# A change to a kernel

A Trainium2 kernel in raw Bass. Each change is traced through the code before it is run; then its result is given, and at the end why.

## The inputs

From the reference program:

~~~python
D_MODEL = 1024
BATCH = 1
SEQ = 256
DEPTH = 2
DEC_BATCH = 8
DEC_SEQ = 4
PAST_LEN = 2048
PAGE_SIZE = 128
N_AB_LAYERS = (DEPTH + 1) // 2
N_C_LAYERS = DEPTH // 2
H_A = 8
N_A = 64
C_A = H_A * N_A
W_LORA = 64
A_LORA = 64
G_LORA = 128
A_SHIFT_COLS = 3 * C_A + W_LORA + A_LORA + G_LORA
RWKV_GN_EPS = 64e-5
H_B = 4
DK_B = 128
DV_B = 128
C_B = H_B * DV_B
RET_CHUNK = 128
ROPE_THETA = 10000.0
RET_GN_EPS = 1e-5
AB_COLS = A_SHIFT_COLS + 2 * H_B * DK_B + 2 * C_B
H_C = 8
DK_C = 128
DV_C = 128
C_C = H_C * DV_C
CONV_W = 4
GDN_CHUNK = 64
N_QKV_C = 2 * H_C * DK_C + C_C
C_COLS = N_QKV_C + 2 * H_C + C_C
D_FF = 2816
LN_EPS = 1e-5
DEEPNORM_ALPHA = (2 * DEPTH) ** 0.25
DEEPNORM_BETA = (8 * DEPTH) ** -0.25
kernel_name = 'rwkv7_retnet_gdn_macaron_deepnorm_step'
~~~

The reference program's inputs, by name, type and shape:

~~~text
x_prompt: float32 [1, 256, 1024]
x_sample: float32 [8, 4, 1024]
state_rwkv_shift: float32 [1, 8, 1792]
state_rwkv: float32 [1, 8, 8, 64, 64]
state_ret: float32 [1, 8, 4, 128, 128]
state_gdn_conv: float32 [1, 8, 3, 3072]
state_gdn: float32 [1, 8, 8, 128, 128]
ln_g: float32 [2, 3, 1024]
ln_b: float32 [2, 3, 1024]
ffn_w_gate: float32 [2, 2, 1024, 2816]
ffn_w_up: float32 [2, 2, 1024, 2816]
ffn_w_down: float32 [2, 2, 2816, 1024]
ab_w_in: float32 [1, 1024, 3840]
ab_w_out: float32 [1, 1024, 1024]
rwkv_mu: float32 [1, 1792]
rwkv_w0: float32 [1, 512]
rwkv_w2: float32 [1, 64, 512]
rwkv_a0: float32 [1, 512]
rwkv_a2: float32 [1, 64, 512]
rwkv_g2: float32 [1, 128, 512]
rwkv_k_k: float32 [1, 512]
rwkv_k_a: float32 [1, 512]
rwkv_r_k: float32 [1, 8, 64]
rwkv_gn_g: float32 [1, 512]
rwkv_gn_b: float32 [1, 512]
ret_gn_g: float32 [1, 512]
ret_gn_b: float32 [1, 512]
gdn_w_in: float32 [1, 1024, 4112]
gdn_conv_w: float32 [1, 4, 3072]
gdn_A_log: float32 [1, 8]
gdn_dt_bias: float32 [1, 8]
gdn_norm_g: float32 [1, 128]
gdn_w_out: float32 [1, 1024, 1024]
~~~

## The kernel

This version passes the check below. Parts that the changes do not touch are left out, as marked.

~~~python
from contextlib import ExitStack
import numpy as np
import concourse.bass as bass
from concourse import mybir
F32 = mybir.dt.float32
F32R = mybir.dt.float32r
ALU = mybir.AluOpType
ACT = mybir.ActivationFunctionType
P = 128
D = 1024
DT = D // P
SEQ, DB, DS = 256, 8, 4
# ... lines 13 to 20 left out
CH = 64
LEVELS = 6
HA, HB, HC = 8, 4, 8
ZA, ZB = 14, 16
QKV = 24
# ... lines 26 to 80 left out
    half = np.linspace(0.0, 1.0, 64, dtype=f)
# ... lines 82 to 120 left out
def plan_jobs():
    jobs = []
# ... lines 123 to 129 left out
    jobs.extend((k, t) for k in ("lora_w", "lora_a", "gate") for t in range(4))
# ... lines 131 to 138 left out
        jobs.extend((k, j, c) for k in ("OH", "QG") for c in range(2))
    jobs.extend(("chain", c, e) for c in range(1, 4) for e in range(2))
    jobs.extend(("OS", q, e) for q in range(2) for e in range(2))
    jobs.extend([("sgram", 0), ("sgram", 1), ("sMV", 0), ("sY", 0), ("sP", 0), ("sP", 1), ("sXT", 0), ("sX", 0),
                 ("sU", 0), ("sO", 0)])
    jobs.extend(("sS", t) for t in range(4))
    jobs.extend((k, t) for k in ("gnm", "gnv") for t in range(4))
    jobs.extend(("rot", t) for t in range(8))
    jobs.extend([("rkn", 0), ("rkn", 1), ("rkn", 2), ("rQ", 0), ("rvn", 0), ("rvn", 1), ("rQ", 1), ("rvn", 2),
                 ("ratt", 0), ("rQ", 2), ("ratt", 1), ("rQ", 3), ("rsatt", 0), ("rS", 0), ("rS", 1)])
    jobs.extend([("rO", 0), ("rO", 1), ("rgm", 0), ("rO", 2), ("rgm", 1), ("rgv", 0), ("rO", 3), ("rgm", 2),
                 ("rgv", 1), ("rgm", 3), ("rgv", 2), ("rgv", 3)])
    jobs.extend(("rsS", h, q) for h in range(4) for q in range(2))
    norm(1)
    norm(2)
    norm(3)
# ... lines 155 to 167 stand in the diff
        jobs.extend([[], [], [("dsU", 1)], [("dsT", 1)]][ck])
        jobs.extend(("dU", ck, e) for e in range(2))
# ... lines 170 to 177 stand in the diff
    return {k: n for n, k in enumerate(jobs)}
JOBS = plan_jobs()
def bank_of(key):
    return JOBS[key] % JOB_BANKS
# ... lines 182 to 225 left out
G_C, G_ZG, G_RAW, G_ACC, G_CIN = 0, 6912, 9216, 16776, 17400
G_COUT, G_L2, G_SQ = 18000, 19200, 23808
G_BATCH, G_PAD, G_XV, G_XK, G_KD, G_SMALL = 9216, 15360, 17664, 19712, 21760, 23808
def delta_kernel(nc, a):
    ctx = ExitStack()
    with ctx:
# ... lines 232 to 234 left out
        def sem(name):
            if name not in _sems:
                _sems[name] = ctx.enter_context(nc.semaphore(name))
            return _sems[name]
# ... lines 239 to 288 left out
        def full(key):
            return filled[bank_of(key)], uses_before(key) + 1
        def empty(key):
            return drained[bank_of(key)], uses_before(key)
        def out(key):
            return drained[bank_of(key)], uses_before(key) + 1
        def stage_read(eng, stage):
            kind, n, u0, use = TABLE[stage]
            for b in range(4):
                mine = sum(1 for k in range(n) if k % 4 == b and (kind != "down" or k % 2 == 0))
                if mine:
                    eng.wait_ge(bank_free[b], use[b] + mine)
# ... lines 301 to 353 left out
        def half(c):
            return slice(CH * c, CH * c + CH)
        def chunk(j, c):
            return slice(P * j + CH * c, P * j + CH * c + CH)
        def wide8(name):
            return bc(C(name), 1, 8)
# ... lines 360 to 371 left out
        def ab_tensor(pe, env):
            start, stage = env["start"], env["stage"]
            def fin(ins, key):
                ins.then_inc(filled[bank_of(key)], 1)
# ... lines 376 to 435 left out
            for j in range(2):
# ... lines 437 to 440 left out
                pe.wait_ge(*out(("gram", j, 1, 1)))
# ... lines 442 to 520 left out
            J2 = slice(SEQ, T)
# ... lines 522 to 594 left out
            def by_token(key, t0, j):
                bank = start((key, j))
                for h in range(4):
                    mm = pe.transpose(bank[0:P if j < 2 else NS, h * P:(h + 1) * P], b_z[:, t0 + h, tok(j)], C("ident"))
                fin(mm, (key, j))
# ... lines 600 to 726 left out
        def ab_scalar(act, env):
            link = env["link"]
            def jb(key, w=512):
                return jobb[bank_of(key)][:, 0:w]
            def copy(key, dst, src, scale=1.0):
                nc.scalar.activation(dst, src, ACT.Copy, scale=scale).then_inc(drained[bank_of(key)], 1)
            def rows_in(i, j, u0, use):
# ... lines 734 to 759 left out
                elif k == 10:
                    nc.scalar.activation(m(A_TB, 1152), m(A_TB, 1152), ACT.Exp, scale=-0.5).then_inc(sem("knorm"), 1)
                elif k == 11:
                    act.wait_ge(sem("cums"), 1)
                    nc.scalar.activation(m(A_EIN, 1152), m(A_CUM, 1152), ACT.Exp).then_inc(sem("ein"), 1)
                elif k == 12:
                    nc.scalar.activation(m(A_LD, 1152), m(A_LD, 1152), ACT.Exp).then_inc(sem("eld"), 1)
            env["stage"]("za", rows_in)
            act.wait_ge(sem("ein"), 1)
            nc.scalar.activation(m(A_CUM, 1152), m(A_CUM, 1152), ACT.Exp, scale=-1.0).then_inc(sem("ecum"), 1)
            nc.scalar.activation(m(A_EE, 1152), m(A_EE, 1152), ACT.Exp).then_inc(sem("exps"), 1)
# ... lines 771 to 813 left out
            def between_zb(i, j, u0, use):
# ... lines 815 to 824 left out
                elif k == 2:
                    act.wait_ge(*out(("gnv", 3)))
                    nc.scalar.activation(a_rs, a_rs, ACT.Exp, scale=-0.5).then_inc(sem("gn_rstd"), 1)
# ... lines 828 to 860 left out
            nc.scalar.activation(r[:, 0:1152], r[:, 0:1152], ACT.Exp, scale=-0.5).then_inc(sem("rg_rstd"), 1)
# ... lines 862 to 876 left out
        def ab_vector(dve, env):
            link = env["link"]
            V = nc.vector
            def jb(key, w=512):
                return jobb[bank_of(key)][:, 0:w]
            def read(ins, key):
                ins.then_inc(drained[bank_of(key)], 1)
            def shift(i, j, u0, use):
# ... lines 885 to 917 left out
                elif k == 10:
# ... lines 919 to 923 left out
                    V.tensor_tensor(es, cs[:, :, :, DS - 1:DS].to_broadcast([P, 4, DB, DS]), cs,
                                    ALU.subtract).then_inc(sem("cums"), 1)
# ... lines 926 to 954 left out
            for j in range(2):
# ... lines 956 to 962 left out
                dve.wait_ge(*out(("gram", j, 0, 1)))
                dve.wait_ge(*out(("gram", j, 1, 1)))
                link(V.tensor_tensor(TT[j], AT[j][:, :, 0:CH], wide8("levc0"), ALU.mult))
                V.tensor_tensor(TT[j], wide8("idc"), TT[j], ALU.subtract).then_inc(sem("tt0"), 1)
# ... lines 967 to 1149 left out
        def invert_vector(dve, tag, tm, tt):
            for l in range(1, LEVELS):
                last = l == LEVELS - 1
                name, dst = ("XT", tt) if last else ("X", tm)
                for j in range(2):
                    for c in range(2):
                        key = (name, tag, j, c, l)
                        dve.wait_ge(*full(key))
                        nc.vector.tensor_tensor(dst[j][half(c)], dst[j][half(c)], jobb[bank_of(key)][half(c)].rearrange(
                            "p (h t) -> p h t", h=8), ALU.subtract).then_inc(drained[bank_of(key)], 1)
# ... lines 1160 to 1165 left out
        def ab_pool(pool, env):
            link = env["link"]
            G = nc.gpsimd
# ... lines 1169 to 1181 left out
            G.tensor_tensor(a_z[:, 4:8, :], a_k1, a_z[:, 4:8, :], ALU.mult).then_inc(sem("k_scaled"), 1)
# ... lines 1183 to 1189 left out
            G.tensor_tensor(kr[:, :, 1, :], a_z[:, 0:4, :], a_ein, ALU.mult).then_inc(sem("rp"), 1)
            stage_read(pool, "za")
            G.tensor_copy(a_lc, a_zp[:, :, SEQ:ZPW:5]).then_inc(sem("last_rows"), 1)
# ... lines 1193 to 1196 left out
            G.tensor_tensor(m(A_A, 1152), m(A_A, 1152), m(A_EE, 1152), ALU.mult).then_inc(sem("operands_pool"), 1)
# ... lines 1198 to 1213 left out
            G.tensor_tensor(s_a, lt, bc(C("lev1", NROW)[:, 0:NS], 1, 8), ALU.mult).then_inc(sem("s_masked"), 1)
# ... lines 1215 to 1227 left out
            for t in range(8):
                pool.wait_ge(*full(("rot", t)))
                G.tensor_tensor(b_z[:, t, :], b_z[:, t, :], C("cos"), ALU.mult).then_inc(sem("cosine"), 1)
            pool.wait_ge(sem("gn_done"), 4)
            G.tensor_tensor(m(A_GATE, 1152), m(A_LD, 1152), m(A_GATE, 1152), ALU.mult).then_inc(sem("y_rwkv"), 1)
# ... lines 1233 to 1245 left out
        def invert_pool(pool, tag, at_, am):
            for l in range(1, LEVELS):
                for j in range(2):
                    if l > 1:
                        pool.wait_ge(*full(("Y", tag, j, 1, l - 1)))
                    else:
                        for e in range(2):
                            pool.wait_ge(*out(("gram", j, e, 1)))
                    nc.gpsimd.tensor_tensor(am[j], at_[j][:, :, 0:CH], wide8(f"levc{l}"),
                                            ALU.mult).then_inc(sem("masked"), 1)
        g_c = m(G_C, QKV, T)
        g_kq = m(G_C, 2, 8, T)
# ... lines 1258 to 1264 left out
        g_gb = r[:].rearrange("p (h t) -> p h t", h=HC)
        g_aq, g_tm, g_lt, g_ym, g_am, g_tt = ([m(G_BATCH + 1024 * i + 512 * j, 8, CH) for j in range(2)]
                                              for i in range(6))
        g_aq4, g_lt4, g_dif = (m(G_BATCH + 1024 * i, 4, 4, CH) for i in (0, 2, 4))
# ... lines 1269 to 1271 left out
        g_xv, g_kd = m(G_XV, 4, 4, P), m(G_KD, 4, 4, P)
# ... lines 1273 to 1277 left out
        q_e, q_aq, q_a, q_tt, q_tm, q_xv, q_kd = (m(G_SMALL + 256 * i, 2, P) for i in range(7))
        q_am, q_u, q_y, q_o, q_rms = q_e, q_e, q_a, q_a, m(G_SMALL + 1280, HC, NS)
        q_ks, q_vs = (s0_space[:, at:at + 256].rearrange("p (h t) -> p h t", h=HC) for at in (4096, 4352))
# ... lines 1281 to 1294 left out
        J2 = slice(SEQ, T)
        QRT = [slice(32 * i, 32 * i + 32) for i in range(4)]
        def ch_of(ck):
            return slice(CH * ck, CH * ck + CH)
        def hs(q):
            return slice(4 * q, 4 * q + 4)
        def gdn_tensor(pe, env):
            start, stage = env["start"], env["stage"]
            def fin(ins, key):
                ins.then_inc(filled[bank_of(key)], 1)
# ... lines 1305 to 1338 left out
            def l2_sums(k):
                for t in (2 * k - 2, 2 * k - 1):
                    if t < 0:
                        continue
                    pe.wait_ge(sem("qk_sq"), t + 1)
# ... lines 1344 to 1350 stand in the diff
                    for e in range(2):
# ... lines 1352 to 1366 stand in the diff
                for g in range(2):
                    for x_ in range(2):
                        at = 256 * g + P * x_
                        mm = pe.matmul(bank[:, at:at + P], q_ksr[:, P * g:P * g + P],
                                       g_kq[:, x_, hs(g), J2], start=True, stop=True)
                fin(mm, ("dsgram", 0))
# ... lines 1373 to 1386 left out
            def to_channels(g):
                bank = start(("dsT", g))
                pe.wait_ge(*out(("dsO", g)))
# ... lines 1390 to 1405 left out
            def head_norms(n):
                pe.wait_ge(sem("o_sq"), (1, 2, 3, 5, 4)[n])
                src = g_c[:, 0:HC, ch_of(n) if n < 4 else J2]
                bank = start(("dnrm", n))
                fin(pe.matmul(bank[:, 0:512 if n < 4 else SEQ], C("ones"), src, start=True, stop=True), ("dnrm", n))
            for l in range(1, LEVELS):
                for j in range(2):
                    banks = [start(("Y", "d", j, e, l)) for e in range(2)]
                    pe.wait_ge(sem("g_masked"), step_count(j, l))
                    if l == 1:
                        pe.wait_ge(sem("g_t0"), j + 1)
                    else:
                        for e in range(2):
                            pe.wait_ge(*out(("X", "d", j, e, l - 1)))
                    for i in range(8):
                        mms = [pe.matmul(banks[e][half(e), i * CH:i * CH + CH], g_am[j][half(e), i, :],
# ... lines 1422 to 1431 stand in the diff
                    bank = start(("dsvk", 0))
                    for n in range(4):
                        src = (q_vsr, q_ksr)[n // 2][:, P * (n % 2):P * (n % 2) + P]
# ... lines 1435 to 1441 stand in the diff
                    if l > 1:
                        pe.wait_ge(sem("g_flipped"), step_count(j, l - 1))
                    for e in range(2):
                        pe.wait_ge(*out(("Y", "d", j, e, l)))
                    for i in range(8):
                        mms = [pe.matmul(banks[e][half(e), i * CH:i * CH + CH], g_tt[j][half(e), i, :],
                                         g_ym[j][half(e), i, :], start=True, stop=True) for e in range(2)]
                    for e in range(2):
# ... lines 1450 to 1457 stand in the diff
                    for g in range(2):
                        mm = pe.matmul(bank[:, g * P:(g + 1) * P], q_am[:, g, :], q_tm[:, g, :], start=True, stop=True)
                    fin(mm, ("dsY", 0))
                elif l == 3:
                    bank = start(("dsXT", 0))
                    pe.wait_ge(*out(("dsY", 0)))
                    for g in range(2):
                        mm = pe.matmul(bank[:, g * P:(g + 1) * P], q_tt[:, g, :], q_y[:, g, :], start=True, stop=True)
                    fin(mm, ("dsXT", 0))
                elif l == 5:
                    small("dsO", 0, q_aq, q_u, ("dsU", 0))
# ... lines 1469 to 1472 left out
            for ck in range(4):
# ... lines 1474 to 1498 left out
                if ck == 0:
                    pe.wait_ge(sem("g_tb"), 2)
                    pe.wait_ge(*out(("dvn", 0)))
# ... lines 1502 to 1515 left out
                pe.wait_ge(*out(("dkn", ck)))
                pe.wait_ge(sem("g_aq"), 1)
                for hp in range(4):
                    mms = [pe.matmul(kbank[e][:, hp * P:(hp + 1) * P], g_kd[half(e), ck, hp, :], uv[half(e), hp, :],
# ... lines 1520 to 1522 left out
                for hp in range(4):
                    mms = [pe.matmul(gemm[e][:, hp * CH:(hp + 1) * CH], uv[half(e), hp, :],
                                     g_aq4[half(e), hp, ck, :], start=ck == 0, stop=ck == 0 or hp == 3)
# ... lines 1526 to 1529 left out
                    state_products(1)
                elif ck < 3:
                    update_round(2 * ck - 1)
# ... lines 1533 to 1540 stand in the diff
                pe.wait_ge(sem(f"round_free{e}"), 4)
            stage("gdo", 6)
        def gdn_scalar(act, env):
            link = env["link"]
            def jb(key, w=512):
                return jobb[bank_of(key)][:, 0:w]
            def done(ins, key):
                ins.then_inc(drained[bank_of(key)], 1)
            def copy(key, dst, src, scale=1.0):
                done(nc.scalar.activation(dst, src, ACT.Copy, scale=scale), key)
# ... lines 1551 to 1556 left out
            def conv_out(k, slot):
                act.wait_ge(sem("conv"), k * 4 + 4)
                nc.scalar.activation(g_c[:, k, 0:SEQ], g_acc[:, slot, 0:SEQ], ACT.Silu)
                nc.scalar.activation(g_c[:, k, SEQ:T].rearrange("p (b s) -> p b s", s=DS), acc_sample(slot),
                                     ACT.Silu).then_inc(sem("conv_out"), 1)
            def conv_in(k0, behind):
                def consume(i, j, u0, use):
# ... lines 1564 to 1569 left out
                    if k0 or not isinstance(i, int) or i or j:
                        conv_out(i * 4 + (k0 + j - 1), (j - 1) % 2)
# ... lines 1572 to 1574 left out
            def decays(k):
# ... lines 1576 to 1578 left out
                copy(key, g_gb[:, h, :], jb(key, T))
            def squares(k):
                for t in (2 * k, 2 * k + 1):
                    act.wait_ge(sem("conv_out"), t + 1)
# ... lines 1583 to 1588 stand in the diff
                nc.scalar.activation(g_zg[:, k, :], gemm[j][:, 0:T], ACT.Copy).then_inc(bank_free[j], 1)
                if k in (0, 1):
                    act.wait_ge(*out(("dl2", 8 * k + 7)))
                    nc.scalar.activation(g_l2[k], g_l2[k], ACT.Ln).then_inc(sem("qk_ln"), 1)
# ... lines 1593 to 1604 stand in the diff
            def from_state(g):
                key = ("dsX", g)
                act.wait_ge(*full(key))
                nc.scalar.activation(q_o[:, g, :], jb(key)[:, P:2 * P], ACT.Copy, scale=q_tok[:, 3, g:g + 1]
                                     ).then_inc(sem("q_os"), 1)
            def to_channels(g):
                key = ("dsT", g)
                act.wait_ge(*full(key))
                copy(key, g_out[:, hs(g), J2], jb(key, P).rearrange("p (h t) -> p h t", h=4))
            def logs(n):
                key = ("dnrm", n)
                act.wait_ge(*full(key))
                dst, w = (g_rms[:, n], 512) if n < 4 else (q_rms, SEQ)
                done(nc.scalar.activation(dst, jb(key, w).rearrange("p (h t) -> p h t", h=HC), ACT.Ln,
                                          bias=C("eps")[:, 4:5], scale=1.0 / P), key)
            env["stage"]("ba", beta)
            stage_read(act, "ba")
            link(nc.scalar.activation(rows_e, rows_g, ACT.Abs))
            link(nc.scalar.activation(rows_e, rows_e, ACT.Exp, scale=-1.0))
            nc.scalar.activation(par[R32, PCOLS["alog"][0]:PCOLS["alog"][0] + 1], pc("alog", 0, R32), ACT.Exp)
            nc.scalar.activation(rows_e, rows_e, ACT.Ln, bias=C("eps", R32)[:, 5:6]).then_inc(sem("soft"), 1)
            env["stage"]("qk", conv_in(0, decays))
            env["stage"]("v", conv_in(16, squares))
            conv_out(QKV - 1, (QKV - 1) % 2)
            act.wait_ge(*out(("gtok", 0)))
            nc.scalar.activation(g_tok[:, 2], g_tok[:, 2], ACT.Exp)
            act.wait_ge(*out(("gtok4", 0)))
            nc.scalar.activation(q_tok[:, 3, :], q_tok[:, 1, :], ACT.Exp)
            nc.scalar.activation(q_tok[:, 2, :], q_tok[:, 2, :], ACT.Exp).then_inc(sem("tok_exp"), 1)
            env["stage"]("zg", gate)
            for hp in range(4):
# ... lines 1636 to 1657 stand in the diff
                elif l == 4:
                    key = ("dsvk", 0)
                    act.wait_ge(*full(key))
                    for n, (dst, col) in enumerate(((q_xv, 0), (q_kd, 2))):
                        for g in range(2):
                            at = (2 * n + g) * P
                            ins = nc.scalar.activation(dst[:, g, :], jb(key)[:, at:at + P], ACT.Copy,
                                                       scale=q_tok[:, col, g:g + 1])
# ... lines 1666 to 1670 left out
            for ck in range(4):
# ... lines 1672 to 1685 left out
                else:
                    if ck == 3:
                        to_channels(1)
                        act.wait_ge(*out(("dsT", 1)))
                        nc.scalar.activation(g_c[:, 0:HC, J2], g_out[:, :, J2], ACT.Square).then_inc(sem("o_sq"), 1)
# ... lines 1691 to 1697 left out
                for e in range(2):
                    nc.scalar.activation(g_out[:, e::2, ch_of(ck)], gemm[e][:, 0:SEQ].rearrange("p (h t) -> p h t", h=4),
                                         ACT.Copy, scale=pc("ng")).then_inc(sem(f"o_free{e}"), 1)
            logs(4)
            logs(3)
            act.wait_ge(*out(("dnrm", 3)))
            nc.scalar.activation(q_rms, q_rms, ACT.Exp, scale=-0.5)
            nc.scalar.activation(g_rms, g_rms, ACT.Exp, scale=-0.5).then_inc(sem("rms"), 1)
            act.wait_ge(sem("gdn_s_stored0"), 64)
            for d in range(DT):
                act.wait_ge(sem("y_gdn"), d // 4 + 1)
                nc.scalar.activation(xhi[:, d, :], g_c[:, 16 + d, :], ACT.Copy).then_inc(x_hi, 1)
# ... lines 1710 to 1713 left out
        def gdn_vector(dve, env):
            link = env["link"]
            V = nc.vector
            def jb(key, w=512):
                return jobb[bank_of(key)][:, 0:w]
# ... lines 1719 to 1722 left out
            def conv(k0, behind):
                def consume(i, j, u0, use):
                    k = i * 4 + (k0 + j)
                    dve.wait_ge(bank_free[j], i + (use[j] + 1))
                    wait_count(dve, sem("conv_out"), i * 4 + (k0 + j - 1))
# ... lines 1728 to 1759 left out
            for lo, hi, n in ((0, SEQ, CH), (SEQ, T, DS)):
                a_ = rows_g[:, lo:hi].rearrange("p (c s) -> p c s", s=n)
                o_ = rows_e[:, lo:hi].rearrange("p (c s) -> p c s", s=n)
                V.tensor_tensor(o_, a_[:, :, n - 1:n].to_broadcast([HC, (hi - lo) // n, n]), a_,
                                ALU.subtract).then_inc(sem("rows"), 1)
            dve.wait_ge(sem("rows"), 2)
            for n, src in enumerate((rows_b, rows_g, rows_e)):
                rows = slice(0, HC) if n == 0 else R32
                own = C("sel8", rows).rearrange("p (h c) -> p h c", h=HC)[:, :, 0:NS]
                V.tensor_tensor(q_rows[n], bc(src[:, J2], 1, HC), own, ALU.mult).then_inc(sem("rows4"), 1)
            env["stage"]("qk", conv(0, None))
# ... lines 1771 to 1777 left out
            env["stage"]("v", conv(16, l2_max))
            l2_max(8)
            l2_max(9)
            V.tensor_copy(g_cout[:, :, 0:3], g_raw[:, :, SEQ:SEQ + 3])
# ... lines 1782 to 1790 stand in the diff
                    for e in range(2):
                        V.tensor_tensor(g_dif[half(e)], g_gb[half(e), e::2, 0:SEQ].rearrange(
                            "p h (c t) -> p h c t", c=4), bc(g_tok[half(e), 1], 3, CH), ALU.subtract
                                        ).then_inc(sem("g_sub"), 1)
# ... lines 1795 to 1830 stand in the diff
                src = jb(key).rearrange("p (g x t) -> p g x t", g=2, x=2)
                dve.wait_ge(sem("g_dexp"), 3)
                for g in range(2):
                    V.scalar_tensor_tensor(out=q_a[:, g, :], in0=src[:, g, 1, :], scalar=q_tok[:, 0, g:g + 1],
                                           in1=q_e[:, g, :], op0=ALU.mult, op1=ALU.mult).then_inc(sem("q_a"), 1)
# ... lines 1836 to 1840 left out
                link(V.tensor_tensor(q_tt, bc(C("ident"), 1, 2), q_tt, ALU.subtract))
# ... lines 1842 to 1859 left out
            def into_states(y):
                for h in range(4):
                    key = ("dsS", 1, y, h)
                    dve.wait_ge(*full(key))
                    dve.wait_ge(sem("s0_scaled"), 4 + h + 1)
                    o = g_s0[4 + h][:, 4 * y:4 * y + 4, :]
                    read(V.tensor_tensor(o, o, jb(key).rearrange("p (b v) -> p b v", b=4), ALU.add), key)
# ... lines 1867 to 1910 left out
            for ck in range(4):
                if ck > 0:
                    key = ("dKS", ck)
                    dve.wait_ge(*full(key))
                    dve.wait_ge(*out(("dvn", ck)))
# ... lines 1916 to 1937 left out
                elif ck == 3:
                    dve.wait_ge(*out(("dsT", 1)))
                    dve.wait_ge(sem("gated"), 1)
                    dve.wait_ge(sem("o_sq"), 4)
# ... lines 1942 to 1949 stand in the diff
            V.tensor_tensor(g_out[:, :, J2], g_out[:, :, J2], q_rms, ALU.mult).then_inc(sem("o_normed"), 1)
            for q in range(2):
                o = g_out[:, hs(q), 0:SEQ].rearrange("p h (c t) -> p h c t", c=4)
                V.tensor_tensor(o, o, m(G_XV, 4, HC, CH).rearrange("p c h t -> p h c t")[:, hs(q)], ALU.mult
# ... lines 1954 to 1959 stand in the diff
            G = nc.gpsimd
            stage_read(pool, "down2")
            pool.dma_start(g_cin, a["conv_in"]).then_inc(sem("conv_in"), 16)
            G.memset(g_raw[:, :, 0:3], 0.0)
            pool.wait_ge(sem("conv_in"), 16)
            G.tensor_copy(g_raw[:, :, 3 + SEQ:PADW].rearrange("p k (b s) -> p k b s", s=7)[:, :, :, 0:3],
                          g_cin).then_inc(sem("conv_pad"), 1)
            pool.wait_ge(sem("conv_rows"), 1)
            pool.dma_start(a["conv_out"], g_cout).then_inc(sem("conv_stored"), 16)
# ... lines 1969 to 1971 left out
            def pads(g, k_):
                for x_, src in enumerate((k_, g_c[:, hs(g), J2])):
                    ins = G.tensor_copy(q_pad[:, x_].rearrange("p h (b i) -> p h b i", i=36)[:, :, :, 0:DS],
                                        src.rearrange("p h (b i) -> p h b i", i=DS))
                ins.then_inc(sem("q_padded"), 1)
            pool.wait_ge(sem("conv_out"), QKV)
            link(G.memset(q_pad, 0.0))
            for j in range(2):
                pool.wait_ge(sem("g_dexp"), j + 1)
                G.tensor_tensor(g_lt4[:, 2 * j:2 * j + 2], m(G_BATCH + 3072, 4, 4, CH)[:, 2 * j:2 * j + 2],
                                bc(g_tok[:, 0, 2 * j:2 * j + 2, :], 3, CH), ALU.mult).then_inc(sem("g_weighed"), 1)
                G.tensor_tensor(g_aq[j], g_ym[j], bc(C("upc")[:, CH:2 * CH], 1, 8), ALU.mult
# ... lines 1984 to 1994 stand in the diff
                pool.wait_ge(sem("g_eg"), 1)
                G.tensor_copy(g_egc[:, :, 0:4], g_gb[:, :, CH - 1:SEQ:CH])
                link(G.tensor_copy(g_egc[:, :, 4:12], g_gb[:, :, SEQ + DS - 1:T:DS]))
                for h in (6, 7):
                    pool.dma_start(g_s0[h], a["gdn_in"][:, h]).then_inc(sem("gdn_in1"), 16)
            def gate(n):
# ... lines 2001 to 2003 left out
                o = g_out[:, :, ch_of(n)]
                G.tensor_tensor(o, o, g_zg[:, :, ch_of(n)], ALU.mult).then_inc(sem("o_gated"), 1)
            for l in range(1, LEVELS):
                for j in range(2):
# ... lines 2008 to 2010 left out
                    else:
                        pool.wait_ge(sem("g_l"), 2 * j + 2)
                    G.tensor_tensor(g_am[j], g_lt[j], wide8(f"lowc{l}"), ALU.mult).then_inc(sem("g_masked"), 1)
                if l == 1:
                    sample_inputs()
                else:
                    q = l - 2
                    if l == 4:
                        for ck in range(4):
                            pool.wait_ge(*full(("dkn", ck)))
                    o = g_c[:, 4 * q:4 * q + 4, 0:SEQ]
                    G.tensor_tensor(o, o, g_gb[:, hs(q % 2), 0:SEQ], ALU.mult).then_inc(sem("q_scaled"), 1)
            pool.wait_ge(*full(("dsX", 0)))
            pads(1, q_ks[:, 4:8, :])
            for h in range(4):
                G.tensor_tensor(g_s0[h], g_s0[h], bc(g_egc[:, h, 4:12], 2, P), ALU.mult).then_inc(sem("s0_scaled"), 1)
# ... lines 2027 to 2103 left out
        def split_lo(dve, i, c, w):
            dve.wait_ge(hi_ready, i * 4 + (c + 1))
            nc.vector.tensor_tensor(wlo[c % SPL][:, 0:w], raw[c % RAW][:, 0:w],
                                    whi[c % SPL][:, 0:w].bitcast(F32), ALU.subtract).then_inc(lo_ready, 1)
        @block.tensor
        def _(pe):
            at = [0]
            def start(key):
                assert JOBS[key] == at[0], (key, at[0])
                at[0] += 1
                wait_count(pe, *empty(key))
                return jobb[bank_of(key)]
            def stage(name, version, behind=None, late=None):
                kind, n, u0, use = TABLE[name]
                w_ = T if late is None else TX
                if late is not None:
                    var_bank = start(("var", late))
                    k_ = sorted(LATE_SCALE).index(late) + 1
                def body(i, j):
                    pe.wait_ge(lo_ready, i * 4 + (u0 + j + 1))
                    s = (u0 + j) % SPL
                    if kind == "down":
                        bank, parts, f0 = gemm[j - j % 2], 11, 11 * (j % 2)
                        hi, lo = hhi, hlo
                    else:
                        bank, parts, f0 = gemm[j], 8, 0
                        hi, lo = xhi_all, xlo_all
                    first_unit = isinstance(i, int) and i == 0 and j == 0
                    if first_unit and late is not None:
                        pe.wait_ge(sem("bias_hi"), k_)
                        pe.wait_ge(sem("bias_lo"), k_)
                    if kind == "down" and isinstance(i, int) and i == 0 and j < 2:
                        pe.wait_ge(hid_lo, FT * version + 11 * (j + 1))
                    if kind != "down" or j % 2 == 0:
                        wait_count(pe, bank_free[j], i + use[j])
                    for q in range(parts):
                        w = slice(q * P, (q + 1) * P)
                        first = q == 0 and f0 == 0
                        last = q == parts - 1 and (kind != "down" or j % 2 == 1)
                        if first_unit and kind != "down":
                            pe.wait_ge(x_hi, DT * version + q + 1)
                        pe.matmul(bank[:, 0:w_], whi[s][:, w], hi[:, f0 + q, 0:w_], start=first, stop=False)
                        pe.matmul(bank[:, 0:w_], wlo[s][:, w], hi[:, f0 + q, 0:w_], start=False, stop=False)
                        if first_unit and kind != "down":
                            pe.wait_ge(x_lo[q % 2], DT // 2 * version + q // 2 + 1)
                        mm = pe.matmul(bank[:, 0:w_], whi[s][:, w], lo[:, f0 + q, 0:w_], start=False, stop=last)
                        if first_unit and late is not None:
                            pe.wait_ge(sem("squared"), DT * late + q + 1)
                            sq = pe.matmul(var_bank[:, 0:T], C("mean"), x[:, q, :], start=q == 0, stop=q == DT - 1)
                            if q == DT - 1:
                                sq.then_inc(filled[bank_of(("var", late))], 1)
                    mm.then_inc(unit_done, 1)
                    if behind:
                        behind(4 * i + j)
                units(pe, n, body, peel=True, loop=kind not in WRITTEN_OUT)
# ... lines 2159 to 2196 left out
        def _(act):
            chain = [0]
            def link(ins):
                chain[0] += 1
                ins.then_inc(sem("act_chain"), 1)
                act.wait_ge(sem("act_chain"), chain[0])
            def stage(name, consume):
                kind, n, u0, use = TABLE[name]
                def body(i, j):
                    w = next_width(u0, kind, i, j)
                    if kind not in SPLIT_FIRST:
                        consume(i, j, u0, use)
                    if w and not left_to_norm(name, i, j):
                        split_hi(act, i, u0 + j + 2, w)
                    if kind in SPLIT_FIRST:
                        consume(i, j, u0, use)
                units(act, n, body, peel=u0 == 0 or kind in SPLIT_FIRST, loop=kind not in WRITTEN_OUT)
# ... lines 2214 to 2298 left out
        def _(dve):
            chain = [0]
            def link(ins):
                chain[0] += 1
                ins.then_inc(sem("dve_chain"), 1)
                dve.wait_ge(sem("dve_chain"), chain[0])
            def stage(name, consume):
                kind, n, u0, use = TABLE[name]
                def body(i, j):
                    w = next_width(u0, kind, i, j)
                    if kind not in SPLIT_FIRST:
                        consume(i, j, u0, use)
                    if w and not left_to_norm(name, i, j):
                        split_lo(dve, i, u0 + j + 2, w)
                    if kind in SPLIT_FIRST:
                        consume(i, j, u0, use)
                units(dve, n, body, peel=u0 == 0 or kind in SPLIT_FIRST, loop=kind not in WRITTEN_OUT)
# ... lines 2316 to 2365 left out
            def norm(n, stage_name):
# ... lines 2367 to 2371 left out
                if late:
# ... lines 2373 to 2375 left out
                    nc.vector.tensor_tensor(xlo_all[:, :, T:TX], bc(par[:, LN_B + DT * n:LN_B + DT * n + DT], 2, 2),
                                            xhi_all[:, :, T:TX].bitcast(F32), ALU.subtract).then_inc(sem("bias_lo"), 1)
# ... lines 2378 to 2402 left out
                if f"norm{n}" != phases[-1]:
                    for d in range(DT):
                        dve.wait_ge(x_hi, DT * X_VERSION[n] + d + 1)
                        nc.vector.scalar_tensor_tensor(out=xlo[:, d, :], in0=r3[:, d, :],
                                                       scalar=pc("ln_b", n * DT + d),
                                                       in1=xhi[:, d, :].bitcast(F32), op0=ALU.add,
                                                       op1=ALU.subtract).then_inc(x_lo[d % 2], 1)
# ... lines 2410 to 2432 left out
        def _(pool):
# ... lines 2434 to 2436 left out
            def link(ins):
                chain[0] += 1
                ins.then_inc(sem("pool_chain"), 1)
                pool.wait_ge(sem("pool_chain"), chain[0])
# ... lines 2441 to 2451 left out
            def split_hidden(ffn):
                use = TABLE[f"up{ffn}"][3]
                def tile(i, h):
# ... lines 2455 to 2461 left out
                    nc.gpsimd.tensor_tensor(hlo[:, f, :], hb[:, h, :], hhi[:, f, :].bitcast(F32),
                                            ALU.subtract).then_inc(hid_lo, 1)
# ... lines 2464 to 2495 left out
            if "gdn0" in phases:
                pool.wait_ge(sem("conv_stored"), 16)
# ... lines 2498 to 2545 left out
    for name, key in (("mu", "rwkv_mu"), ("w0", "rwkv_w0"), ("a0", "rwkv_a0"), ("kk", "rwkv_k_k"), ("ka", "rwkv_k_a"),
                      ("rk", "rwkv_r_k"), ("gng", "rwkv_gn_g"), ("gnb", "rwkv_gn_b"), ("rgg", "ret_gn_g"),
                      ("rgb", "ret_gn_b")):
# ... lines 2549 to 2590 left out
~~~

## The check

Each version is built for the chip and then run in the instruction-level simulator with its race detector on. The run must end, and the outputs must be finite and agree with the reference within bounds. A version can fail by a data race, a semaphore race, a deadlock, NaN or inf, wrong values, a read of memory that it has not written, or a refusal by the build. The simulator fills memory that was never written with NaN and refuses most reads of bytes that still belong to an earlier tile.

## Change 1, to the kernel above

~~~diff
--- before.py
+++ after.py
@@ -155,13 +155,15 @@
     jobs.extend(("dgb", h) for h in range(8))
     jobs.extend([("gtokb", 0), ("gtok", 0), ("gtok4b", 0), ("gtok4", 0)])
     jobs.extend(("dl2", t) for t in range(16))
+    jobs.extend(("dvn", ck) for ck in range(3))
     jobs.extend(("dgram", hp) for hp in range(4))
+    jobs.append(("dvn", 3))
     for l in range(1, LEVELS):
         jobs.extend(("Y", "d", j, e, l) for j in range(2) for e in range(2))
-        jobs.extend([[("dvn", 0), ("dvn", 1)], [("dkn", 0), ("dkn", 1)], [("dkn", 2), ("dkn", 3)],
+        jobs.extend([[], [("dkn", 0), ("dkn", 1)], [("dkn", 2), ("dkn", 3)],
                      [("dsvk", 0), ("dsX", 0)], [("dsU", 0)]][l - 1])
         jobs.extend(("X", "d", j, e, l) for j in range(2) for e in range(2))
-        jobs.extend([[("dsgram", 0), ("dvn", 2), ("dvn", 3)], [("dsY", 0)], [("dsXT", 0)], [], [("dsO", 0)]][l - 1])
+        jobs.extend([[("dsgram", 0)], [("dsY", 0)], [("dsXT", 0)], [], [("dsO", 0)]][l - 1])
     for ck in range(4):
         if ck > 0:
             jobs.append(("dKS", ck))
@@ -170,8 +172,8 @@
         jobs.append(("dnrm", ck - 1) if ck else ("dsT", 0))
         jobs.extend(("dKV", ck, e) for e in range(2))
         jobs.extend([[("dsX", 1)], [], [("dsO", 1)], [("dnrm", 4)]][ck])
+    jobs.append(("dnrm", 3))
     jobs.extend(("dsS", 1, 0, h) for h in range(4))
-    jobs.append(("dnrm", 3))
     jobs.extend(("dsS", 1, 1, h) for h in range(4))
     norm(4)
     norm(5)
@@ -1344,7 +1346,6 @@
                     bank = start(("dl2", t))
                     fin(pe.matmul(bank[:, 0:T], C("ones"), g_sq[:, t % 4, :], start=True, stop=True), ("dl2", t))
             stage("v", 5, l2_sums)
-            stage("zg", 5, lambda k: l2_sums(8) if k == 0 else None)
             def by_token(name, ck, t0):
                 bank = start((name, ck))
                 for hp in range(4):
@@ -1352,15 +1353,27 @@
                         mm = pe.matmul(bank[half(e), hp * P:(hp + 1) * P], g_c[:, t0 + 2 * hp + e, ch_of(ck)],
                                        C("ident"), start=True, stop=True)
                 fin(mm, (name, ck))
-            pe.wait_ge(sem("qk_norm"), 2)
-            for hp in range(4):
-                bank = start(("dgram", hp))
-                for ck in range(4):
-                    for e in range(2):
-                        h = 2 * hp + e
-                        mm = pe.matmul(bank[half(e), ck * P:(ck + 1) * P], g_c[:, 8 + h, ch_of(ck)],
-                                       g_kq[:, :, h, ch_of(ck)], start=True, stop=True)
-                fin(mm, ("dgram", hp))
+            def gram():
+                pe.wait_ge(sem("qk_norm"), 2)
+                for hp in range(4):
+                    bank = start(("dgram", hp))
+                    for ck in range(4):
+                        for e in range(2):
+                            h = 2 * hp + e
+                            mm = pe.matmul(bank[half(e), ck * P:(ck + 1) * P], g_c[:, 8 + h, ch_of(ck)],
+                                           g_kq[:, :, h, ch_of(ck)], start=True, stop=True)
+                    fin(mm, ("dgram", hp))
+            def behind_gate(k):
+                if k == 0:
+                    l2_sums(8)
+                elif k in (3, 4, 5):
+                    pe.wait_ge(sem("conv_out"), QKV)
+                    by_token("dvn", k - 3, 16)
+                elif k == 6:
+                    gram()
+                elif k == 7:
+                    by_token("dvn", 3, 16)
+            stage("zg", 5, behind_gate)
             def sample_gram():
                 bank = start(("dsgram", 0))
                 pe.wait_ge(sem("q_stacked"), 1)
@@ -1422,10 +1435,7 @@
                                          g_tm[j][half(e), i, :], start=True, stop=True) for e in range(2)]
                     for e in range(2):
                         fin(mms[e], ("Y", "d", j, e, l))
-                if l == 1:
-                    for ck in range(2):
-                        by_token("dvn", ck, 16)
-                elif l < 4:
+                if l in (2, 3):
                     for ck in (2 * l - 4, 2 * l - 3):
                         by_token("dkn", ck, 8)
                 elif l == 4:
@@ -1435,7 +1445,7 @@
                         mm = pe.transpose(bank[:, n * P:(n + 1) * P], src, C("ident"))
                     fin(mm, ("dsvk", 0))
                     state_products(0)
-                else:
+                elif l == 5:
                     small("dsU", 0, q_tm, q_xv, ("dsX", 0))
                 for j in range(2):
                     banks = [start(("X", "d", j, e, l)) for e in range(2)]
@@ -1450,8 +1460,6 @@
                         fin(mms[e], ("X", "d", j, e, l))
                 if l == 1:
                     sample_gram()
-                    for ck in (2, 3):
-                        by_token("dvn", ck, 16)
                 elif l == 2:
                     bank = start(("dsY", 0))
                     pe.wait_ge(sem("q_t0"), 1)
@@ -1533,8 +1541,8 @@
                     if ck == 2:
                         small("dsO", 1, q_aq, q_u, ("dsU", 1))
             head_norms(4)
+            head_norms(3)
             updates(0)
-            head_norms(3)
             updates(1)
             for e in range(2):
                 pe.wait_ge(sem(f"o_free{e}"), 4)
@@ -1583,6 +1591,10 @@
                     if t >= 4:
                         act.wait_ge(*full(("dl2", t - 4)))
                     nc.scalar.activation(g_sq[:, t % 4, :], g_c[:, t, :], ACT.Square).then_inc(sem("qk_sq"), 1)
+            def values(ck):
+                key = ("dvn", ck)
+                act.wait_ge(*full(key))
+                copy(key, g_xv[:, ck], jb(key).rearrange("p (h v) -> p h v", h=4))
             def gate(i, j, u0, use):
                 k = 4 * i + j
                 act.wait_ge(unit_done, u0 + k + 1)
@@ -1593,12 +1605,16 @@
                 elif k in (2, 3):
                     act.wait_ge(sem("qk_ln"), k - 1)
                     nc.scalar.activation(g_l2[k - 2], g_l2[k - 2], ACT.Exp, scale=-0.5).then_inc(sem("qk_root"), 1)
-                elif k == 4:
-                    act.wait_ge(sem("g_diff"), 2)
-                    for dif in (*g_ym, q_e):
-                        nc.scalar.activation(dif, dif, ACT.Exp, scale=-1.0).then_inc(sem("g_dexp"), 1)
-                elif k == 5:
-                    nc.scalar.activation(g_gb, g_gb, ACT.Exp).then_inc(sem("g_eg"), 1)
+                    if k == 2:
+                        act.wait_ge(sem("g_diff"), 2)
+                        for dif in (*g_ym, q_e):
+                            nc.scalar.activation(dif, dif, ACT.Exp, scale=-1.0).then_inc(sem("g_dexp"), 1)
+                elif k in (4, 5, 6):
+                    if k == 4:
+                        act.wait_ge(sem("conv_stored"), 16)
+                    values(k - 4)
+                    if k == 5:
+                        nc.scalar.activation(g_gb, g_gb, ACT.Exp).then_inc(sem("g_eg"), 1)
             def copy_small(name, g, dst):
                 act.wait_ge(*full((name, g)))
                 copy((name, g), dst, jb((name, g), P))
@@ -1636,22 +1652,15 @@
                 key = ("dgram", hp)
                 act.wait_ge(*full(key))
                 copy(key, g_qk[:, hp], jb(key).rearrange("p (c x t) -> p c x t", c=4, x=2)[:, :, 0, :])
-            def values(cks):
-                for ck in cks:
-                    key = ("dvn", ck)
-                    act.wait_ge(*full(key))
-                    copy(key, g_xv[:, ck], jb(key).rearrange("p (h v) -> p h v", h=4))
-            act.wait_ge(sem("conv_stored"), 16)
+            act.wait_ge(sem("qk_norm"), 1)
+            values(3)
             for l in range(1, LEVELS):
                 for j in range(2):
                     for e in range(2):
                         key = ("Y", "d", j, e, l)
                         act.wait_ge(*full(key))
                         copy(key, g_ym[j][half(e)], jb(key)[half(e)].rearrange("p (i t) -> p i t", i=8))
-                if l == 1:
-                    values((0, 1))
-                    values((2, 3))
-                elif l == 2:
+                if l == 2:
                     key = ("dsY", 0)
                     act.wait_ge(*full(key))
                     copy(key, q_y, jb(key, 256).rearrange("p (g t) -> p g t", g=2))
@@ -1782,9 +1791,21 @@
             V.tensor_copy(g_cout[:, :, 3:27].rearrange("p k (b s) -> p k b s", s=3),
                           g_raw[:, :, 3 + SEQ:PADW].rearrange("p k (b s) -> p k b s", s=7)[:, :, :, 4:7]
                           ).then_inc(sem("conv_rows"), 1)
+            def first_inverse(j):
+                dve.wait_ge(sem("g_weighed"), 2 * j + 2)
+                for hp in (2 * j, 2 * j + 1):
+                    key = ("dgram", hp)
+                    dve.wait_ge(*full(key))
+                    src = jb(key).rearrange("p (c x t) -> p c x t", c=4, x=2)
+                    V.tensor_tensor(g_lt4[:, hp], src[:, :, 1, :], g_lt4[:, hp], ALU.mult).then_inc(sem("g_l"), 1)
+                dve.wait_ge(sem("g_l"), 2 * j + 2)
+                link(V.tensor_tensor(g_tt[j], g_lt[j], wide8("lowc0"), ALU.mult))
+                link(V.tensor_tensor(g_tt[j], wide8("idc"), g_tt[j], ALU.subtract))
+                V.transpose(g_tm[j].rearrange("p i t -> p (i t)"), g_tt[j].rearrange("p i t -> p (i t)")
+                            ).then_inc(sem("g_t0"), 1)
             def between(i, j, u0, use):
                 k = 4 * i + j
-                if k == 1:
+                if k == 0:
                     dve.wait_ge(sem("conv_rows"), 1)
                     for h in range(HC):
                         dve.wait_ge(*out(("dgb", h)))
@@ -1795,36 +1816,25 @@
                     for g in range(2):
                         V.tensor_scalar(q_a[:, g, :].rearrange("p (h t) -> p h t", h=4), g_gb[:, hs(g), J2],
                                         q_tok[:, 1, g:g + 1], None, ALU.subtract).then_inc(sem("g_sub"), 1)
-                elif k == 2:
+                elif k == 1:
                     dve.wait_ge(sem("g_sub"), 4)
                     for d_, a_ in ((g_e1, g_dif1), (q_e, q_a)):
                         V.scalar_tensor_tensor(out=d_, in0=a_, scalar=-1.0, in1=a_, op0=ALU.mult, op1=ALU.max
                                                ).then_inc(sem("g_diff"), 1)
-                elif k == 4:
+                elif k == 3:
                     dve.wait_ge(sem("qk_root"), 1)
                     V.scalar_tensor_tensor(out=m(G_C, 8 * T), in0=m(G_C, 8 * T), scalar=QSCALE, in1=g_l2[0],
                                            op0=ALU.mult, op1=ALU.mult).then_inc(sem("qk_norm"), 1)
-                elif k == 5:
+                elif k == 4:
                     dve.wait_ge(sem("qk_root"), 2)
                     V.tensor_tensor(m(G_C + 8 * T, 8 * T), m(G_C + 8 * T, 8 * T), g_l2[1],
                                     ALU.mult).then_inc(sem("qk_norm"), 1)
+                elif k in (6, 7):
+                    first_inverse(k - 6)
             dve.wait_ge(sem("tok_exp"), 1)
             link(V.scalar_tensor_tensor(out=q_tok[:, 4, :], in0=q_tok[:, 3, :], scalar=-1.0, in1=q_tok[:, 0, :],
                                         op0=ALU.mult, op1=ALU.mult))
             env["stage"]("zg", between)
-            for j in range(2):
-                dve.wait_ge(sem("g_weighed"), 2 * j + 2)
-                for hp in (2 * j, 2 * j + 1):
-                    key = ("dgram", hp)
-                    dve.wait_ge(*full(key))
-                    src = jb(key).rearrange("p (c x t) -> p c x t", c=4, x=2)
-                    dve.wait_ge(*out(key))
-                    V.tensor_tensor(g_lt4[:, hp], src[:, :, 1, :], g_lt4[:, hp], ALU.mult).then_inc(sem("g_l"), 1)
-                dve.wait_ge(sem("g_l"), 2 * j + 2)
-                link(V.tensor_tensor(g_tt[j], g_lt[j], wide8("lowc0"), ALU.mult))
-                link(V.tensor_tensor(g_tt[j], wide8("idc"), g_tt[j], ALU.subtract))
-                V.transpose(g_tm[j].rearrange("p i t -> p (i t)"), g_tt[j].rearrange("p i t -> p (i t)")
-                            ).then_inc(sem("g_t0"), 1)
             def sample_system():
                 key = ("dsgram", 0)
                 dve.wait_ge(*full(key))
@@ -1942,8 +1952,7 @@
                     o = g_out[:, :, J2]
                     V.scalar_tensor_tensor(out=o, in0=o, scalar=pc("ng"), in1=g_zg[:, :, J2], op0=ALU.mult,
                                            op1=ALU.mult).then_inc(sem("s_gated"), 1)
-            for y in range(2):
-                into_states(y)
+            into_states(0)
             dve.wait_ge(sem("s_gated"), 1)
             dve.wait_ge(sem("rms"), 1)
             dve.wait_ge(sem("o_gated"), 4)
@@ -1954,6 +1963,7 @@
                                 ).then_inc(sem("y_gdn"), 1)
             dve.wait_ge(sem("gdn_s_stored0"), 64)
             low_parts(dve, V, 6, 0, lambda d: g_c[:, 16 + d, :])
+            into_states(1)
             env["stage"]("gdo", env["residual"](ALPHA, "out"))
         def gdn_pool(pool, env):
             link = env["link"]
@@ -1984,11 +1994,11 @@
                                 ).then_inc(sem("g_weighed"), 1)
             pool.wait_ge(sem("g_dexp"), 3)
             G.tensor_tensor(q_aq, q_e, bc(C("up4b"), 1, 2), ALU.mult).then_inc(sem("q_up"), 1)
-            pool.wait_ge(sem("qk_norm"), 2)
-            stage_read(pool, "zg")
-            G.tensor_copy(q_vs, g_c[:, 16:24, J2])
-            G.tensor_copy(q_ks, g_c[:, 8:16, J2]).then_inc(sem("q_stacked"), 1)
             def sample_inputs():
+                pool.wait_ge(sem("qk_norm"), 2)
+                stage_read(pool, "zg")
+                G.tensor_copy(q_vs, g_c[:, 16:24, J2])
+                G.tensor_copy(q_ks, g_c[:, 8:16, J2]).then_inc(sem("q_stacked"), 1)
                 states_in(0)
                 pool.wait_ge(sem("q_stacked"), 1)
                 pads(0, q_ks[:, 0:4, :])
~~~

### Trace

1. Hunks in order.
- plan_jobs a: `dvn` 0..2 move before `dgram`, `dvn` 3 after it; they leave the level-1 lists. The job numbers, banks and `uses_before` of the jobs in between follow.
- plan_jobs b: `("dnrm", 3)` moves before `dsS,1,0,*`.
- PE a: `stage("zg")` moves down and gets `behind_gate`: `l2_sums(8)` at k=0, `dvn` at k=3,4,5, `gram()` at k=6, `dvn` 3 at k=7. Waits `conv_out`, `qk_norm`.
- PE b, c, d: `dvn` calls leave the level loop; `else` becomes `l == 5`.
- PE e: `head_norms(3)` before `updates(0)`.
- ACT a, b: `values(ck)` at k=4,5,6 writes `g_xv`; the `g_dexp` exps move to k=2; `conv_stored` wait at k=4.
- ACT c: `qk_norm>=1` wait, then `values(3)` after the `dgram` copies.
- DVE a: `first_inverse` runs inside the stage at k=6,7, without `dve.wait_ge(*out(key))`; the other steps move one k earlier.
- DVE b: `into_states(1)` moves behind `low_parts`.
- Pool: the `q_vs`/`q_ks` copies move into `sample_inputs`.

2. Job order against the `start` assert. PE order: dl2 14,15 (k=0, t = 14, 15), dvn 0,1,2, dgram 0..3, dvn 3, Y level 1, X level 1, dsgram. The plan lists the same. Tail: dnrm 4, dnrm 3, dsS 1,0,*, dsS 1,1,*, which matches `head_norms(4)`, `head_norms(3)`, `updates(0)`, `updates(1)`. The use of k up to 7 needs 8 units, consistent with `g_zg[:, k, :]` over 8 heads. The assert holds.

3. Who reads a `dgram` bank? ACT: `act.wait_ge(*full(key))` then `copy(key, g_qk[:, hp], jb(key)...[:, :, 0, :])`, which increments `drained`. DVE: `dve.wait_ge(*full(key))` then `V.tensor_tensor(g_lt4[:, hp], src[:, :, 1, :], ...)`, which increments only `g_l`. Before the change `dve.wait_ge(*out(key))` stood between those two DVE lines, so the DVE read followed the ACT read. In `first_inverse` that line is gone.

4. Does another line order the two readers? DVE waits in `first_inverse(0)`: `g_weighed>=2` (Pool, behind `g_dexp`, incremented by ACT at k=2) and `full(dgram)` (PE). These tie DVE only to ACT's k=2 work. Earlier DVE waits `qk_root>=2` tie it to ACT k=3. The `split_lo` wait on `hi_ready` ties it to ACT's `split_hi` within the stage, which precedes the copies in ACT's stream. So DVE never waits for the `dgram` copies.

5. The other direction: does ACT wait for DVE's read? ACT's copies follow `env["stage"]("zg", gate)`. Gate k=7 waits `unit_done >= u0+8`. PE unit 7 waits `lo_ready` for its own weights, split by DVE at k=5 (`u0 + j + 2`), before `first_inverse`. The added `act.wait_ge(sem("qk_norm"), 1)` comes after the copies and refers to DVE k=3. No ACT line waits on `g_l` or `g_t0` before the copies. If k=6,7 still split weights for a later stage, `split_hi` is left out and is not printed.

6. Run the timeline. PE: unit 6, `gram()` fills dgram 0..3, unit 7, dvn 3. DVE: k=6 reads dgram 0, 1 on `full`, then two linked ops and a transpose; k=7 waits `g_weighed>=4` and reads dgram 2, 3. ACT: after unit 7 completes, copies `g_zg[:, 7]`, then reads dgram 0, 1, 2, 3. DVE's reads of dgram 2, 3 and ACT's reads of the same banks are both released by PE alone and fall in the same window. Both cover all 128 partitions, at disjoint columns (x=1 and x=0). The Trainium skill, "PSUM — Partial Sum Buffer", states that two different engines on one bank × quadrant collide, ScalarE read with VectorE read included, and also at disjoint columns. The pair is unordered on every schedule, for all four hp.

7. Bank reuse after `dgram`. `start` waits only on `empty(key)`, the `drained` count, which ACT alone increments for these jobs. This also held before the change. Jobs after dgram 3: dvn 3, then Y(d,0,0,1), Y(d,0,1,1), Y(d,1,0,1), Y(d,1,1,1). The Y matmuls for j=0 wait `g_t0>=1` and `g_masked`, which cover DVE's reads of dgram 0, 1 (through `g_l>=2`); j=1 waits `g_t0>=2`, covering all four. `dvn` 3 has no such wait. `JOB_BANKS` is left out. With 4 banks, dvn 3 takes dgram 0's bank: PE waits for ACT's drain only and may overwrite while DVE's read is unordered. With 3 banks, dgram 3 would already have reused dgram 0's bank without cover in the passing code, so 3 is excluded. For larger counts the inserted job shifts Y by one: with 4 banks Y(0,0) lands on dgram 1 (covered) and Y(0,1) on dgram 2, which `g_t0>=1` does not cover. This is a second possible race, dependent on the unprinted constant.

8. Deadlock in the new interleave? PE dvn ck (behind k=3+ck) is drained by ACT at k=4+ck, which needs unit 4+ck, issued after that dvn: no cycle. `gram()` waits `qk_norm>=2` (DVE k=4, needing ACT k=3's `qk_root`): available. dgram jobs reuse banks of dl2 or dvn jobs; with 4 banks dgram 3 needs dvn 2 drained at ACT k=6, which needs unit 6, already issued. dvn 3 needs at worst dgram 0's drain, which needs unit 7, issued before it. ACT k=2 waits `g_diff>=2` from DVE k=1, which depends only on `dgb` and its own k=0. DVE k=6 needs Pool's `g_weighed`, behind `g_dexp` from ACT k=2. The chain resolves.

9. `g_xv` written earlier. G_XV = 17664, four chunks of 512 words: ck 0 17664..18176, ck 1 ..18688, ck 2 ..19200, ck 3 19200..19712. `g_cout` at 18000 is covered by `conv_stored>=16` at k=4. ck 3 overlaps `g_l2` at G_L2 = 19200; `g_l2[0]` spans 2304 words (T = 288) and is read by DVE's first `qk_norm` op, so `qk_norm>=1` before `values(3)` closes it. The tail of `g_cin` (17400..17976) was read before `conv_pad`, upstream of the conv chain.

10. ACT `Exp` on `g_gb` at k=5: DVE's reads of `g_gb` end with `g_sub>=4`, before `g_diff>=2`, which ACT waits at k=2. Ordered. `g_dif` at 9216+4096 overlays `g_raw`; DVE k=0 keeps `conv_rows>=1`, as k=1 did.

11. Pool: `sample_inputs` now runs after the level-1 `g_masked` ops, which wait on `g_l` from DVE k=6,7; no consumer of `q_stacked` precedes them (`sample_gram` follows X level 1). No cycle there.

12. Tail: `into_states(1)` follows `low_parts`, which is left out, and `gdn_s_stored0>=64`. Whether those stores need y=1 is not printed. PE `updates(1)` needs banks drained by `into_states(0)` or by earlier (1,1,h) reads; ACT's `x_hi` needs `y_gdn`, incremented before. The printed lines give no cycle.

13. Weighing. The certain fault is steps 3 to 6: ACT and DVE read the same `dgram` PSUM banks with no order, after the removal of `dve.wait_ge(*out(key))`. Step 7 adds a possible PE overwrite on those same banks. Both are data races and come before the tail. The forecast is a PSUM bank conflict reported at the `dgram` reads.

Verdict before the run: it fails with a data race (chance of passing: 10 in 100).

### Result

The version failed with a data race.

~~~text
PsumBankConflict: PSUM bank conflict (core 0): Activation READ(job2) and the earlier DVE READ(job2) both use PSUM bank 6, partitions 0-31, and nothing orders them: the earlier instruction is DVE instruction #900 and engine Activation is only synchronized with DVE instructions through #898.
Prior Instruction I-12191 : DVE TensorTensor wait:S[filled2]>=54 out=[dt.float32@M_set+11264:[[25728, 128], [1, 256]]] in=[dt.float32@job2_set+64:[[512, 128], [128, 4], [1, 64]], dt.float32@M_set+11264:[[25728, 128], [1, 256]]] op=AluOpType.mult  update:S[g_l]++1
Current Instruction I-10024 : ACT Activation wait:S[filled2]>=54 out=[dt.float32@M_set+22784:[[25728, 128], [1, 256]]] in=[dt.float32@job2_set:[[512, 128], [128, 4], [1, 64]], 0, 1, 0] func=ActivationFunctionType.Copy  update:S[drained2]++1
~~~

## Trying a fix

Steps 3 to 6 found this: I-12191 is the DVE product for hp 0 in `first_inverse`, I-10024 the ACT copy into `g_qk`; both wait only `filled2>=54`. Making ACT wait for `g_l` orders them and lets `drained` cover both reads, closing step 7 too.

~~~diff
--- before.py
+++ after.py
@@ -1652,4 +1652,5 @@
                 key = ("dgram", hp)
                 act.wait_ge(*full(key))
+                act.wait_ge(sem("g_l"), hp + 1)
                 copy(key, g_qk[:, hp], jb(key).rearrange("p (c x t) -> p c x t", c=4, x=2)[:, :, 0, :])
             act.wait_ge(sem("qk_norm"), 1)
~~~

DVE adds one to `g_l` per `dgram` bank in hp order, so count `hp + 1` covers the matching read, and PE's later drain waits inherit it. DVE reaches `g_l` 4 through PE's `gram()`, Pool's `g_weighed` and ACT's k=2 exps, all before the new wait, so no cycle shows. The main risk is a second fault in the tail, where `into_states(1)` now follows the left-out `low_parts`. Chance of passing: 77 in 100.

The patched version passed the check.

The run confirms in the simulator that the `g_l` wait orders both readers; it shows no overwrite by `("dvn", 3)`, and no run tested that wait without the other hunks. The patched version was not run on a chip. The patch cures the fault. It gives up ACT copying before DVE's product: for hp 2 and 3 it also waits behind `first_inverse(0)`'s linked operations. With 4 banks, restoring `out(key)` in DVE would order the two readers but leave DVE's read of `dgram` 0 uncovered against `("dvn", 3)` (not run).

## Why change 1 failed

In the original kernel `dve.wait_ge(*out(key))` held DVE's read behind ACT's `drained` increment; `first_inverse` drops that line.

The rule comes from the Trainium skill, "PSUM — Partial Sum Buffer": two engines may not use one bank × quadrant at once, read against read at disjoint columns included. On a chip, reads that overlap in time raise `PSUM_COLLISION` and mostly return wrong data (not run).

The trace in hindsight. Steps 3 to 6 decided it, with the right cause.
- Step 4, "tie DVE only to ACT's k=2 work": with 4 banks, `full(("dgram", 1))` follows `empty`, drained by ACT's `values(0)` at k=4, which is still before the copies.
- Step 6, "released by PE alone": DVE also waits on Pool's `g_weighed>=4`.
- Step 8, "depends only on `dgb` and its own k=0": `tok_exp` and `hi_ready` also gate it.

`job2` in bank 6 makes `JOB_BANKS` = 4 likely, so step 7's overwrite was likely real (not run). The patched version settles step 12's deadlock doubt in the simulator. Steps 5, 7, 9 (`g_cin`) and 12 rested on left-out lines.

To carry over. When a change moves a PSUM reader and drops its wait on another engine's `drained` count, check that two readers on different engines in one bank × quadrant are still ordered one way or the other. Also check that PE's next write there comes after both reads, through the increment that frees the bank or through another wait.
